# Filler matmuls on the Tensor engine between gather ticks of the memory-attention stage

A Trainium2 kernel in raw Bass, reviewed for correctness before it was run.

## The reference

~~~python
import jax, jax.numpy as jnp
from jax import lax
import numpy as np
D_MODEL = 1024
BATCH = 1
SEQ = 1024
DEPTH = 1
DEC_BATCH = 8
DEC_SEQ = 8
PAST_LEN = 4096
PAGE_SIZE = 128
N_MEM = 256
D_CONV = 512
CONV_WIDTH = 31
N_HEADS = 8
HEAD_DIM = 64
D_ATT = N_HEADS * HEAD_DIM
N_IDX_HEADS = 8
IDX_DIM = 64
TOPK_MAX = 256
MEM_HEADS = 4
MEM_HEAD_DIM = 128
D_MEM = MEM_HEADS * MEM_HEAD_DIM
N_BRANCH = 3
D_FF = -(-8 * D_MODEL // (3 * 256)) * 256
Q_BLOCK = 128
EPS = 1e-6
NEG = -1e30
SPLITS = [2 * D_CONV, D_ATT, D_ATT, D_ATT, N_IDX_HEADS * IDX_DIM, IDX_DIM, N_IDX_HEADS, D_MEM, N_BRANCH * D_MODEL]
D_IN = sum(SPLITS)
kernel_name = 'hybrid_conv_dsa_mem_decoder_step'
def rmsnorm(x, g):
    xf = x.astype(jnp.float32)
    y = xf * lax.rsqrt(jnp.mean(xf * xf, axis=-1, keepdims=True) + EPS)
    return (y * g.astype(jnp.float32)).astype(x.dtype)
def layernorm(x, g, b):
    xf = x.astype(jnp.float32)
    mu = jnp.mean(xf, axis=-1, keepdims=True)
    xc = xf - mu
    y = xc * lax.rsqrt(jnp.mean(xc * xc, axis=-1, keepdims=True) + EPS)
    return (y * g.astype(jnp.float32) + b.astype(jnp.float32)).astype(x.dtype)
def branch_inputs(x, g_mix, w_in):
    n, t = x.shape[:2]
    z = rmsnorm(x, g_mix) @ w_in
    offs = np.cumsum(SPLITS)[:-1].tolist()
    glu, q, k, v, qi, ki, wi, qm, gates = jnp.split(z, offs, axis=-1)
    ga, gb = jnp.split(glu, 2, axis=-1)
    u = ga * jax.nn.sigmoid(gb)
    q = q.reshape(n, t, N_HEADS, HEAD_DIM)
    k = k.reshape(n, t, N_HEADS, HEAD_DIM)
    v = v.reshape(n, t, N_HEADS, HEAD_DIM)
    qi = qi.reshape(n, t, N_IDX_HEADS, IDX_DIM)
    qm = qm.reshape(n, t, MEM_HEADS, MEM_HEAD_DIM)
    gates = jax.nn.sigmoid(gates).reshape(n, t, N_BRANCH, D_MODEL)
    return u, q, k, v, qi, ki, wi, qm, gates
def conv_branch(u_ext, w_dw, b_dw, g_ln, b_ln, w_out):
    c = lax.conv_general_dilated(u_ext, w_dw[:, None, :], window_strides=(1,), padding='VALID',
                                 dimension_numbers=('NWC', 'WIO', 'NWC'), feature_group_count=D_CONV)
    c = jax.nn.silu(layernorm(c + b_dw, g_ln, b_ln))
    return c @ w_out
def indexer_scores(qi, wi, ki):
    dots = jnp.einsum('nthd,nld->nthl', qi, ki).astype(jnp.float32) * (IDX_DIM ** -0.5)
    return jnp.einsum('nth,nthl->ntl', wi.astype(jnp.float32) * (N_IDX_HEADS ** -0.5), jax.nn.relu(dots))
def select_keys(scores, qpos, n_sel):
    L = scores.shape[-1]
    causal = jnp.arange(L)[None, None, :] <= qpos[None, :, None]
    _, idx = lax.top_k(jnp.where(causal, scores, NEG), n_sel)
    valid = idx <= qpos[None, :, None]
    return idx, valid
def sparse_attend(q, kg, vg, valid):
    s = jnp.einsum('nthd,ntkhd->nthk', q, kg).astype(jnp.float32) * (HEAD_DIM ** -0.5)
    s = jnp.where(valid[:, :, None, :], s, NEG)
    p = jax.nn.softmax(s, axis=-1).astype(vg.dtype)
    return jnp.einsum('nthk,ntkhd->nthd', p, vg)
_gather_rows = jax.vmap(lambda a, i: a[i])
def dsa_prompt(q, k, v, qi, ki, wi):
    b, s = q.shape[:2]
    n_sel = min(TOPK_MAX, s // 4)
    nb = s // Q_BLOCK
    def blocks(a):
        return jnp.swapaxes(a.reshape((b, nb, Q_BLOCK) + a.shape[2:]), 0, 1)
    def one_block(args):
        qb, qib, wib, bi = args
        qpos = bi * Q_BLOCK + jnp.arange(Q_BLOCK)
        idx, valid = select_keys(indexer_scores(qib, wib, ki), qpos, n_sel)
        return sparse_attend(qb, _gather_rows(k, idx), _gather_rows(v, idx), valid)
    out = lax.map(one_block, (blocks(q), blocks(qi), blocks(wi), jnp.arange(nb)))
    return jnp.swapaxes(out, 0, 1).reshape(q.shape)
def dsa_sample(q, k_new, v_new, qi, ki_new, wi, cache_k, cache_v, cache_idx_k, page_table):
    n, t = q.shape[:2]
    past = page_table.shape[1] * PAGE_SIZE
    n_sel = min(TOPK_MAX, (past + t) // 4)
    ki_past = cache_idx_k[page_table].reshape(n, past, IDX_DIM)
    ki_all = jnp.concatenate([ki_past, ki_new], axis=1)
    qpos = past + jnp.arange(t)
    idx, valid = select_keys(indexer_scores(qi, wi, ki_all), qpos, n_sel)
    in_past = (idx < past)[..., None, None]
    pidx = jnp.minimum(idx, past - 1)
    phys = _gather_rows(page_table, pidx // PAGE_SIZE)
    off = pidx % PAGE_SIZE
    nidx = jnp.clip(idx - past, 0, t - 1)
    kg = jnp.where(in_past, cache_k[phys, off], _gather_rows(k_new, nidx))
    vg = jnp.where(in_past, cache_v[phys, off], _gather_rows(v_new, nidx))
    return sparse_attend(q, kg, vg, valid)
def mem_kv(mem, g, w):
    n, m = mem.shape[:2]
    mk, mv = jnp.split(rmsnorm(mem, g) @ w, 2, axis=-1)
    return mk.reshape(n, m, MEM_HEADS, MEM_HEAD_DIM), mv.reshape(n, m, MEM_HEADS, MEM_HEAD_DIM)
def mem_attend(q, mk, mv):
    s = jnp.einsum('nthd,nmhd->nhtm', q, mk).astype(jnp.float32) * (MEM_HEAD_DIM ** -0.5)
    p = jax.nn.softmax(s, axis=-1).astype(mv.dtype)
    return jnp.einsum('nhtm,nmhd->nthd', p, mv)
def merge_and_ffn(x, oc, oa, om, gates, w_att_out, w_mem_out, w_out, g_ffn, w_ffn_in, w_ffn_out):
    n, t = x.shape[:2]
    oa = oa.reshape(n, t, D_ATT) @ w_att_out
    om = om.reshape(n, t, D_MEM) @ w_mem_out
    m = gates[:, :, 0] * oc + gates[:, :, 1] * oa + gates[:, :, 2] * om
    x = x + m @ w_out
    a, b = jnp.split(rmsnorm(x, g_ffn) @ w_ffn_in, 2, axis=-1)
    return x + (jax.nn.silu(a) * b) @ w_ffn_out
def setup_inputs(seed: int = 0) -> dict:
    key = jax.random.key(seed)
    ks = jax.random.split(key, 32)
    f32 = jnp.float32
    n_pages = PAST_LEN // PAGE_SIZE
    n_used = DEC_BATCH * n_pages
    n_phys = n_used + max(1, n_used // 4)
    def nrm(k, shape, scale=1.0):
        return jax.random.normal(k, shape, f32) * scale
    def gain(k, shape):
        return 1.0 + 0.05 * jax.random.normal(k, shape, f32)
    page_table = jax.random.permutation(ks[0], n_phys)[:n_used].reshape(DEC_BATCH, n_pages).astype(jnp.int32)
    return {
        'x_prompt': nrm(ks[1], (BATCH, SEQ, D_MODEL)),
        'x_sample': nrm(ks[2], (DEC_BATCH, DEC_SEQ, D_MODEL)),
        'mem_prompt': nrm(ks[3], (BATCH, N_MEM, D_MODEL)),
        'cache_conv': nrm(ks[4], (DEPTH, DEC_BATCH, CONV_WIDTH - 1, D_CONV), 0.5),
        'cache_k': nrm(ks[5], (DEPTH, n_phys, PAGE_SIZE, N_HEADS, HEAD_DIM)),
        'cache_v': nrm(ks[6], (DEPTH, n_phys, PAGE_SIZE, N_HEADS, HEAD_DIM)),
        'cache_idx_k': nrm(ks[7], (DEPTH, n_phys, PAGE_SIZE, IDX_DIM)),
        'cache_mem_k': nrm(ks[8], (DEPTH, DEC_BATCH, N_MEM, MEM_HEADS, MEM_HEAD_DIM)),
        'cache_mem_v': nrm(ks[9], (DEPTH, DEC_BATCH, N_MEM, MEM_HEADS, MEM_HEAD_DIM)),
        'page_table': page_table,
        'g_mix': gain(ks[10], (DEPTH, D_MODEL)),
        'w_in': nrm(ks[11], (DEPTH, D_MODEL, D_IN), D_MODEL ** -0.5),
        'w_conv_dw': nrm(ks[12], (DEPTH, CONV_WIDTH, D_CONV), CONV_WIDTH ** -0.5),
        'b_conv_dw': nrm(ks[13], (DEPTH, D_CONV), 0.02),
        'g_conv_ln': gain(ks[14], (DEPTH, D_CONV)),
        'b_conv_ln': nrm(ks[15], (DEPTH, D_CONV), 0.02),
        'w_conv_out': nrm(ks[16], (DEPTH, D_CONV, D_MODEL), D_CONV ** -0.5),
        'w_att_out': nrm(ks[17], (DEPTH, D_ATT, D_MODEL), D_ATT ** -0.5),
        'g_mem': gain(ks[18], (DEPTH, D_MODEL)),
        'w_mem_kv': nrm(ks[19], (DEPTH, D_MODEL, 2 * D_MEM), D_MODEL ** -0.5),
        'w_mem_out': nrm(ks[20], (DEPTH, D_MEM, D_MODEL), D_MEM ** -0.5),
        'w_out': nrm(ks[21], (DEPTH, D_MODEL, D_MODEL), D_MODEL ** -0.5),
        'g_ffn': gain(ks[22], (DEPTH, D_MODEL)),
        'w_ffn_in': nrm(ks[23], (DEPTH, D_MODEL, 2 * D_FF), D_MODEL ** -0.5),
        'w_ffn_out': nrm(ks[24], (DEPTH, D_FF, D_MODEL), D_FF ** -0.5),
        'g_final': gain(ks[25], (D_MODEL,)),
    }
def reference(x_prompt, x_sample, mem_prompt, cache_conv, cache_k, cache_v, cache_idx_k, cache_mem_k, cache_mem_v,
              page_table, g_mix, w_in, w_conv_dw, b_conv_dw, g_conv_ln, b_conv_ln, w_conv_out, w_att_out, g_mem,
              w_mem_kv, w_mem_out, w_out, g_ffn, w_ffn_in, w_ffn_out, g_final):
    xp, xs = x_prompt, x_sample
    b = xp.shape[0]
    conv_p, k_p, v_p, ik_p, mk_p, mv_p = [], [], [], [], [], []
    conv_s, k_s, v_s, ik_s = [], [], [], []
    for l in range(DEPTH):
        u, q, k, v, qi, ki, wi, qm, gates = branch_inputs(xp, g_mix[l], w_in[l])
        u_ext = jnp.concatenate([jnp.zeros((b, CONV_WIDTH - 1, D_CONV), u.dtype), u], axis=1)
        oc = conv_branch(u_ext, w_conv_dw[l], b_conv_dw[l], g_conv_ln[l], b_conv_ln[l], w_conv_out[l])
        oa = dsa_prompt(q, k, v, qi, ki, wi)
        mk, mv = mem_kv(mem_prompt, g_mem[l], w_mem_kv[l])
        om = mem_attend(qm, mk, mv)
        xp = merge_and_ffn(xp, oc, oa, om, gates, w_att_out[l], w_mem_out[l], w_out[l], g_ffn[l], w_ffn_in[l], w_ffn_out[l])
        conv_p.append(u_ext[:, -(CONV_WIDTH - 1):])
        k_p.append(k)
        v_p.append(v)
        ik_p.append(ki)
        mk_p.append(mk)
        mv_p.append(mv)
        u, q, k, v, qi, ki, wi, qm, gates = branch_inputs(xs, g_mix[l], w_in[l])
        u_ext = jnp.concatenate([cache_conv[l].astype(u.dtype), u], axis=1)
        oc = conv_branch(u_ext, w_conv_dw[l], b_conv_dw[l], g_conv_ln[l], b_conv_ln[l], w_conv_out[l])
        oa = dsa_sample(q, k, v, qi, ki, wi, cache_k[l], cache_v[l], cache_idx_k[l], page_table)
        om = mem_attend(qm, cache_mem_k[l], cache_mem_v[l])
        xs = merge_and_ffn(xs, oc, oa, om, gates, w_att_out[l], w_mem_out[l], w_out[l], g_ffn[l], w_ffn_in[l], w_ffn_out[l])
        conv_s.append(u_ext[:, -(CONV_WIDTH - 1):])
        k_s.append(k)
        v_s.append(v)
        ik_s.append(ki)
    y_prompt = rmsnorm(xp, g_final)
    y_sample = rmsnorm(xs, g_final)
    conv_state_prompt = jnp.stack(conv_p)
    k_prompt = jnp.stack(k_p)
    v_prompt = jnp.stack(v_p)
    idx_k_prompt = jnp.stack(ik_p)
    mem_k_prompt = jnp.stack(mk_p)
    mem_v_prompt = jnp.stack(mv_p)
    conv_state_sample = jnp.stack(conv_s)
    k_sample = jnp.stack(k_s)
    v_sample = jnp.stack(v_s)
    idx_k_sample = jnp.stack(ik_s)
    return (y_prompt, y_sample, conv_state_prompt, k_prompt, v_prompt, idx_k_prompt, mem_k_prompt, mem_v_prompt,
            conv_state_sample, k_sample, v_sample, idx_k_sample)
_drawn_inputs = setup_inputs
def setup_inputs(seed=0):
    import zlib
    import numpy as np
    out = dict(_drawn_inputs(seed))
    spreads = {}
    factors = {'b_conv_dw': 4.23, 'g_conv_ln': 2.88, 'b_conv_ln': 7.965}
    for name, (base, spread) in spreads.items():
        noise = np.random.default_rng([zlib.crc32(name.encode()), seed]).standard_normal(out[name].shape)
        drawn = base * np.exp(spread * noise) if base else spread * noise
        out[name] = __import__('jax').numpy.asarray(drawn.astype(out[name].dtype))
    for name, factor in factors.items():
        out[name] = (out[name] * factor).astype(out[name].dtype)
    return out
~~~

## The kernel before

This version passed the check below.

Parts that the change does not touch are left out, as marked.

~~~python
from contextlib import ExitStack, contextmanager
import concourse.bass as bass
from concourse import mybir
F32 = mybir.dt.float32
F32R = mybir.dt.float32r
BF16 = mybir.dt.bfloat16
I32 = mybir.dt.int32
ALU = mybir.AluOpType
ACT = mybir.ActivationFunctionType
AX = mybir.AxisListType.X
P = 128
D = 1024
KD = D // P
NB3 = 3
SEQ = 1024
NSEQ, TDEC = 8, 8
NS = NSEQ * TDEC
NT = SEQ + NS
QB = SEQ // P
PAST, PAGE = 4096, 128
NPAGE = PAST // PAGE
NPHYS = 320
DC, CW = 512, 31
KC = DC // P
HEADS, HD = 8, 64
DA = HEADS * HD
IDXD = 64
MH, MD = 4, 128
NMEM = 256
DFF = 2816
KF = DFF // P
FFN_PARTS = [(0, 6), (6, 6), (12, 6), (18, 4)]
TOPK = 256
EPS = 1e-6
TOKEN_TILES = [(t * P, P) for t in range(QB)] + [(SEQ, NS)]
NPARAM = 4 * KD + 3 * KC
NEG = -1e30
SPANS = [(0, 384), (384, 384), (768, 320)]
TILE_BANKS = [[0, P], [2 * P, 3 * P], [NT - P], [4 * P, 5 * P], [6 * P, 7 * P]]
O_GLU, O_Q, O_K, O_V, O_QI = 0, 1024, 1536, 2048, 2560
O_KI, O_WI, O_QM, O_G = 3072, 3136, 3144, 3656
UL = CW - 1
NG1 = 8
NXT = 5
R_A, R_B, R_C = 0, 4 * NT, 8 * NT
R_D = R_C + KC * (UL + SEQ) + KC * NSEQ * (UL + TDEC)
MOFF = [P * b * (b + 1) // 2 for b in range(QB + 1)]
FB = TOPK // P
NB = QB - FB
IOFF = [MOFF[b] - MOFF[FB] for b in range(QB + 1)]
BITS = 31
NPAIR = NSEQ // 2
HALF = PAST // 2
SW = HALF + NS
PPC = 4
NC2 = NPAGE // (2 * PPC)
NSTEPS = 2 * NPAIR * NC2
# ... lines 58 to 133 left out
class SplitGemm:
    def __init__(self, m, ctx, name, segments, kc, side="left"):
        self.m, self.segments = m, segments
        def sb(n, dt):
            return ctx.enter_context(m.nc.sbuf_tensor(name + n, [P, 2, kc, P], dt, side=side))
# ... lines 139 to 203 left out
    def token_tiles(self, pe, g, r, r0):
# ... lines 205 to 216 left out
        mm.then_inc(self.full[0], 3)
        nc.tensor.matmul(self.m.B[5][:, 0:2], self.m.ones[:, :], self.m.ones[:, 0:2], start=True, stop=True
                         ).then_inc(self.full[1], 3)
    def wait_full(self, eng, r, s, r0, n):
# ... lines 221 to 233 left out
def stage_constants(nc, m):
# ... lines 235 to 237 left out
    with nc.Block() as block:
# ... lines 239 to 260 left out
        def _(dve):
            dve.wait_ge(s_const, 17)
            nc.vector.tensor_scalar(m.bigident[:, :], m.ident[:, :], -NEG, None, ALU.mult).then_inc(s_const, 1)
            nc.vector.tensor_scalar(m.trib[:, :], m.tri[:, :], 1.0 / -NEG, None, ALU.mult).then_inc(s_const, 1)
            dve.wait_ge(s_turned, 1)
# ... lines 266 to 336 left out
def stage_inputs(nc, m):
# ... lines 338 to 342 left out
    WK = IDXD + HEADS
# ... lines 344 to 544 left out
class Gather:
    K_SLOTS, V_SLOTS = 5, 5
    TICKS = 16 * NPAIR + 17
    W = TOPK + NS
    def __init__(self, nc, m, ctx):
        self.nc, self.m = nc, m
        def sb(name, shape, dt=F32):
            return ctx.enter_context(nc.sbuf_tensor(name, shape, dt, side="right"))
# ... lines 553 to 608 left out
    def pe_tick(self, pe, n):
# ... lines 610 to 614 left out
        if i >= 0 and at == 0 and i < NPAIR:
# ... lines 616 to 620 left out
            pe.wait_ge(self.padded, 4 * (i + 1))
            nc.tensor.matmul(m.B[7][:, TOPK:self.W], self.spreadb[:, i * P:(i + 1) * P], m.smask[:, HALF:SW],
                             start=True, stop=False, skip_group_check=True)
            for j in range(4):
                nc.tensor.matmul(m.B[7][32 * j:32 * j + 32, TOPK:self.W], self.q_bd[:, i, j, :], m.kT[:, j, SEQ:NT],
                                 start=False, stop=True, skip_group_check=True)
            for f in range(2):
                mm = nc.tensor.transpose(m.B[7][:, f * P:(f + 1) * P],
                                         self.dots[:, i % 2, f].rearrange("p j n -> p (j n)"), m.ident[:, :])
            mm.then_inc(self.scored, 1)
        if i >= 0 and at == 2 and i < NPAIR:
            pe.wait_ge(self.normed, i + 1)
            for f in range(2):
                nc.tensor.transpose(m.B[7][:, f * P:(f + 1) * P], self.prob[:, f * P:(f + 1) * P], m.ident[:, :])
            nc.tensor.transpose(m.B[7][0:NS, 2 * P:3 * P], self.prob[:, TOPK:self.W], m.ident[:, :]
                                ).then_inc(self.turned, 1)
        for v in self.uses(n):
            self.mix(pe, v)
    def mix(self, pe, v):
# ... lines 640 to 642 left out
        if q == 0:
            pe.wait_ge(self.spread_out, 3 * (i + 1))
            for j in range(4):
                nc.tensor.matmul(out[32 * j:32 * j + 32, :], self.pTn[0:NS, 32 * j:32 * j + 32],
                                 m.vsamp[0:NS, j * P:(j + 1) * P], start=True, stop=False, skip_group_check=True)
        pe.wait_ge(self.v_in[v % self.V_SLOTS], 32 * (v // self.V_SLOTS + 1))
        for f in range(2):
            for j in range(4):
                mm = nc.tensor.matmul(out[32 * j:32 * j + 32, :], self.pT[:, 4 * f + j, q, :],
                                      self.values[:, v % self.V_SLOTS, f, j * P:(j + 1) * P],
                                      start=False, stop=(q == 15 and f == 1), skip_group_check=True)
        mm.then_inc(self.v_used, 1)
    def act_first(self, act):
# ... lines 656 to 703 left out
    def dve_tick(self, dve, n):
# ... lines 705 to 714 left out
        if i >= 0 and at == 1 and i < NPAIR:
            dve.wait_ge(self.scored, i + 1)
            if i:
                dve.wait_ge(self.weighed, i)
            nc.vector.tensor_reduce(self.negtop[:, :], m.B[7][:, 0:self.W], AX, ALU.max, negate=True
                                    ).then_inc(self.neg, 1)
        if i >= 0 and at == 2 and i < NPAIR:
# ... lines 722 to 772 left out
def memory_attention(nc, m, mkvT, mkv, gather, ticks):
    NG = NSEQ // 4
    steps = QB + NSEQ + 2
    with ExitStack() as ctx:
        ck = ctx.enter_context(nc.sbuf_tensor("memc_k", [P, 2, 2, 512], F32))
        cv = ctx.enter_context(nc.sbuf_tensor("memc_v", [P, 2, 2, 512], F32))
        ckT = [[mkvT[:, 4 + 2 * g:6 + 2 * g, :] for g in range(2)],
               [mkv[:, g, 0:512].rearrange("p (h n) -> p h n", h=2) for g in range(2)]]
        prob = ctx.enter_context(nc.sbuf_tensor("mem_prob", [P, 2, MH, NMEM], F32))
        pT = ctx.enter_context(nc.sbuf_tensor("mem_probT", [P, 2, MH, 2, P], F32))
        top = ctx.enter_context(nc.sbuf_tensor("mem_negtop", [P, 2, 4], F32))
        total = ctx.enter_context(nc.sbuf_tensor("mem_total", [P, 2, 4], F32))
        sprob = ctx.enter_context(nc.sbuf_tensor("mem_sprob", [P, NMEM], F32))
        spT = ctx.enter_context(nc.sbuf_tensor("mem_sprobT", [P, 2, P], F32))
        values = [cv[:, 0], cv[:, 1]] + [prob[:, k].rearrange("p h n -> p (h n)").rearrange("p (t n) -> p t n", t=2)
                                         for k in range(2)]
        qpad = m.room[:, R_C + 4 * NT:R_C + 4 * NT + NSEQ * MH * 32].rearrange("p (s h n) -> p s h n", s=NSEQ, h=MH)
        ck_in = [m.sem(f"memc_k_in{i}") for i in range(2)]
        cv_in = [m.sem(f"memc_v_in{i}") for i in range(4)]
        s_kT, s_kTe = m.sem("memc_turned"), [m.sem("memc_kT_act"), m.sem("memc_kT_dve")]
        s_sc, s_neg, s_exp = m.sem("mem_scores"), m.sem("mem_negmax"), m.sem("mem_exp")
        s_inv, s_norm, s_pT = m.sem("mem_inverted"), m.sem("mem_normed"), m.sem("mem_pT")
        s_pTe = [m.sem("mem_pT_act"), m.sem("mem_pT_dve")]
        s_pv, s_out = m.sem("mem_pv"), m.sem("mem_out")
        s_zero, s_pad, s_ssc = m.sem("memc_q_zeroed"), m.sem("memc_q_placed"), m.sem("memc_scores")
        s_sneg, s_sexp, s_sinv, s_snorm = (m.sem("memc_" + n) for n in ("negmax", "exp", "inverted", "normed"))
        s_spT, s_spTe, s_spv = m.sem("memc_pT"), m.sem("memc_pT_placed"), m.sem("memc_pv")
        def sync(sp):
            def keys(s):
                if s >= 2:
                    sp.wait_ge(s_kT, s - 1)
                sp.dma_start(ck[:, s % 2], m.cache_mem_k[s].rearrange("(t p) n -> p t n", p=P)
                             ).then_inc(ck_in[s % 2], 16)
            def load_values(s):
                if s >= 4:
                    sp.wait_ge(s_spv, s - 3)
                elif s >= 2:
                    sp.wait_ge(s_pT, QB - 3 + s)
                sp.dma_start(values[s % 4], m.cache_mem_v[s].rearrange("(t p) n -> p t n", p=P)
                             ).then_inc(cv_in[s % 4], 16)
            for s in range(2):
                keys(s)
            for s in range(2):
                load_values(s)
            for s in range(2, NSEQ):
                keys(s)
                if s < 4:
                    load_values(s)
            for s in range(4, NSEQ):
                load_values(s)
        def gpsimd(pool):
            for i in range(steps):
                for k in ticks[i]:
                    gather.pool_tick(pool, k)
        def tensor(pe):
            def keys_turned(s):
                pe.wait_ge(ck_in[s % 2], 16 * (s // 2 + 1))
                if s < 2:
                    pe.wait_ge(s_exp, QB - 1 + s)
                else:
                    for e in s_kTe:
                        pe.wait_ge(e, s - 1)
                for h in range(MH):
                    for t in range(2):
                        mm = nc.tensor.transpose(m.B[2 * (s % 2) + h // 2][:, (h % 2) * 256 + t * P:][:, 0:P],
                                                 ck[:, s % 2, t, h * MD:(h + 1) * MD], m.ident[:, :])
                mm.then_inc(s_kT, 1)
            def scores(i):
                if i >= 2:
                    pe.wait_ge(s_exp, i - 1)
                for h in range(MH):
                    mm = nc.tensor.matmul(m.B[2 * (i % 2) + h // 2][:, (h % 2) * 256:(h % 2) * 256 + 256],
                                          m.omT[:, h, i * P:(i + 1) * P], mkvT[:, h, 0:NMEM], start=True, stop=True)
                mm.then_inc(s_sc, 1)
            def turn(i):
                pe.wait_ge(s_norm, i + 1)
                if i >= 1:
                    for e in s_pTe:
                        pe.wait_ge(e, i)
                for h in range(MH):
                    for t in range(2):
                        mm = nc.tensor.transpose(m.B[4 + h // 2][:, ((h % 2) * 2 + t) * P:][:, 0:P],
                                                 prob[:, i % 2, h, t * P:(t + 1) * P], m.ident[:, :])
                mm.then_inc(s_pT, 1)
            def mix(i):
                for e in s_pTe:
                    pe.wait_ge(e, i + 1)
                if i >= 1:
                    pe.wait_ge(s_out, i)
                for h in range(MH):
                    for t in range(2):
                        mm = nc.tensor.matmul(m.B[6][:, h * P:(h + 1) * P], mkv[:, t, 512 + h * MD:512 + (h + 1) * MD],
                                              pT[:, i % 2, h, t, :], start=(t == 0), stop=(t == 1))
                mm.then_inc(s_pv, 1)
            def sample_scores(s):
                if s == 0:
                    pe.wait_ge(s_pad, 1)
                    for e in s_pTe:
                        pe.wait_ge(e, QB)
                for e in s_kTe:
                    pe.wait_ge(e, s + 1)
                for h in range(MH):
                    mm = nc.tensor.matmul(m.B[4 + s // 4][32 * h:32 * h + 32, 0:NMEM], qpad[:, s, h, :],
                                          ckT[s % 2][h // 2][:, h % 2, :], start=(s % 4 == 0), stop=(s % 4 == 3))
                mm.then_inc(s_ssc, 1)
            def sample_turn(g):
                pe.wait_ge(s_snorm, g + 1)
                for t in range(2):
                    mm = nc.tensor.transpose(m.B[4 + g][:, 256 + t * P:256 + (t + 1) * P], sprob[:, t * P:(t + 1) * P],
                                             m.ident[:, :])
                mm.then_inc(s_spT, 1)
            def sample_mix(g):
                pe.wait_ge(s_spTe, g + 1)
                if g == 0:
                    pe.wait_ge(s_out, QB)
                for s in range(4 * g, 4 * g + 4):
                    pe.wait_ge(cv_in[s % 4], 16 * (g + 1))
                    for h in range(MH):
                        a = 32 * h + (s % 4) * TDEC
                        for t in range(2):
                            mm = nc.tensor.matmul(m.B[6][:, g * P + a:g * P + a + TDEC],
                                                  values[s % 4][:, t, h * MD:(h + 1) * MD], spT[:, t, a:a + TDEC],
                                                  start=(t == 0), stop=(t == 1))
                    mm.then_inc(s_spv, 1)
            gather.pe_first(pe)
            for i in range(steps):
                if i in (13, 17):
                    sample_turn((i - 13) // 4)
                if i < QB:
                    scores(i)
                if QB - 1 <= i < QB + NSEQ - 1:
                    keys_turned(i - QB + 1)
                if 1 <= i <= QB:
                    turn(i - 1)
                if 2 <= i < QB + 2:
                    mix(i - 2)
                if QB <= i < QB + NSEQ:
                    sample_scores(i - QB)
                if i in (13, 17):
                    sample_mix((i - 13) // 4)
                for k in ticks[i]:
                    gather.pe_tick(pe, k)
        def vector(dve):
            def invert(i):
                dve.wait_ge(s_exp, i + 1)
                nc.vector.reciprocal(total[:, i % 2, :], total[:, i % 2, :]).then_inc(s_inv, 1)
            def negmax(i):
                dve.wait_ge(s_sc, i + 1)
                if i >= 2:
                    dve.wait_ge(s_exp, i - 1)
                for g in range(2):
                    r = nc.vector.tensor_reduce(top[:, i % 2, 2 * g:2 * g + 2],
                                                m.B[2 * (i % 2) + g][:, :].rearrange("p (h n) -> p h n", h=2),
                                                AX, ALU.max, negate=True)
                r.then_inc(s_neg, 1)
            def half_keys(s):
                dve.wait_ge(s_kT, s + 1)
                if s >= 2:
                    dve.wait_ge(s_ssc, s - 1)
                if s == 1:
                    dve.wait_ge(m.mkv_stored, 32)
                nc.vector.tensor_copy(ckT[s % 2][1],
                                      m.B[2 * (s % 2) + 1][:, :].rearrange("p (h n) -> p h n", h=2)
                                      ).then_inc(s_kTe[1], 1)
            def half_turned(i):
                dve.wait_ge(s_pT, i + 1)
                if i >= 2:
                    dve.wait_ge(s_pv, i - 1)
                nc.vector.tensor_copy(pT[:, i % 2, 2:4, :, :],
                                      m.B[5][:, :].rearrange("p (h t n) -> p h t n", h=2, t=2)
                                      ).then_inc(s_pTe[1], 1)
            def pad_queries():
                nc.vector.memset(qpad, 0.0).then_inc(s_zero, 1)
                dve.wait_ge(s_zero, 1)
                src = m.omT[:, 0:MH, SEQ:NT].rearrange("p h (g k t) -> p k g h t", g=NG, k=4)
                for k in range(4):
                    for g in range(NG):
                        cp = nc.vector.tensor_copy(qpad[:, 4 * g + k, :, k * TDEC:(k + 1) * TDEC], src[:, k, g])
                cp.then_inc(s_pad, 1)
            def sample_negmax(g):
                dve.wait_ge(s_ssc, 4 * g + 4)
                nc.vector.tensor_reduce(top[:, 0, g:g + 1], m.B[4 + g][:, 0:NMEM], AX, ALU.max, negate=True
                                        ).then_inc(s_sneg, 1)
            def sample_normalise(g):
                dve.wait_ge(s_sexp, g + 1)
                nc.vector.reciprocal(total[:, 0, g:g + 1], total[:, 0, g:g + 1]).then_inc(s_sinv, 1)
                dve.wait_ge(s_sinv, g + 1)
                nc.vector.tensor_scalar(sprob[:, :], sprob[:, :], total[:, 0, g:g + 1], None, ALU.mult
                                        ).then_inc(s_snorm, 1)
            gather.dve_first(dve)
            for i in range(steps):
                if 1 <= i <= QB:
                    invert(i - 1)
                if i < QB:
                    negmax(i)
                if i in (12, 16):
                    sample_negmax((i - 12) // 4)
                if QB - 1 <= i < QB + NSEQ - 1:
                    half_keys(i - QB + 1)
                if 1 <= i <= QB:
                    half_turned(i - 1)
                if i == 1:
                    pad_queries()
                if i in (12, 16):
                    sample_normalise((i - 12) // 4)
                for k in ticks[i]:
                    gather.dve_tick(dve, k)
        def scalar(act):
            def weigh(i):
                act.wait_ge(s_neg, i + 1)
                if i >= 2:
                    act.wait_ge(s_pT, i - 1)
                for h in range(MH):
                    e = nc.scalar.activation(prob[:, i % 2, h, :],
                                             m.B[2 * (i % 2) + h // 2][:, (h % 2) * 256:(h % 2) * 256 + 256],
                                             ACT.Exp, bias=top[:, i % 2, h:h + 1],
                                             accum_out=total[:, i % 2, h:h + 1])
                e.then_inc(s_exp, 1)
            def normalise(i):
                act.wait_ge(s_inv, i + 1)
                for h in range(MH):
                    n = nc.scalar.activation(prob[:, i % 2, h, :], prob[:, i % 2, h, :], ACT.Copy,
                                             scale=total[:, i % 2, h:h + 1])
                n.then_inc(s_norm, 1)
            def half_keys(s):
                act.wait_ge(s_kT, s + 1)
                if s >= 2:
                    act.wait_ge(s_ssc, s - 1)
                if s == 1:
                    act.wait_ge(m.mkv_stored, 32)
                nc.scalar.copy(ckT[s % 2][0], m.B[2 * (s % 2)][:, :].rearrange("p (h n) -> p h n", h=2)
                               ).then_inc(s_kTe[0], 1)
            def half_turned(i):
                act.wait_ge(s_pT, i + 1)
                if i >= 2:
                    act.wait_ge(s_pv, i - 1)
                nc.scalar.copy(pT[:, i % 2, 0:2, :, :],
                               m.B[4][:, :].rearrange("p (h t n) -> p h t n", h=2, t=2)).then_inc(s_pTe[0], 1)
            def out(i):
                act.wait_ge(s_pv, i + 1)
                nc.scalar.copy(m.omT[:, 0:MH, i * P:(i + 1) * P],
                               m.B[6][:, :].rearrange("p (h n) -> p h n", h=MH)).then_inc(s_out, 1)
            def sample_weigh(g):
                act.wait_ge(s_sneg, g + 1)
                if g:
                    act.wait_ge(s_spT, g)
                nc.scalar.activation(sprob[:, :], m.B[4 + g][:, 0:NMEM], ACT.Exp, bias=top[:, 0, g:g + 1],
                                     accum_out=total[:, 0, g:g + 1]).then_inc(s_sexp, 1)
            def sample_turned(g):
                act.wait_ge(s_spT, g + 1)
                if g:
                    act.wait_ge(s_spv, 4 * g)
                nc.scalar.copy(spT[:, :, :], m.B[4 + g][:, 256:512].rearrange("p (t n) -> p t n", t=2)
# ... lines 1026 to 1114 left out
def first_products(nc, m, score, gemm):
    NJ = NB
    NQ = 2 * NPAIR
    NSTEP = NC2 * NQ
    NSL = 3
    GLU_UNITS, KEY_UNITS, V_UNIT, G_UNIT, NU = 2 * KC, DA // P, 2 * KC + DA // P, 2 * KC + 2 * DA // P, \
        2 * KC + 2 * DA // P + NG1
    V_ROUNDS = (G_UNIT - V_UNIT) // 2
    LAST = NSTEP + 2
    ROW0 = NSTEP - 8
    with ExitStack() as ctx:
        gate = ctx.enter_context(nc.sbuf_tensor("first_out", [P, 2, NT], F32))
        page = ctx.enter_context(nc.sbuf_tensor("ik_page", [P, NSL, PPC, 2, IDXD], F32))
        kT = ctx.enter_context(nc.sbuf_tensor("ik_T", [P, 512], F32))
        relu = ctx.enter_context(nc.sbuf_tensor("ik_relu", [P, 512], F32))
        row = ctx.enter_context(nc.sbuf_tensor("row_out", [P, DA], F32))
# ... lines 1131 to 1136 left out
        HR = 4 * UL
# ... lines 1138 to 1148 left out
        cnt = ctx.enter_context(nc.sbuf_tensor("sel_count", [P, NJ], F32))
        negative = ctx.enter_context(nc.sbuf_tensor("sel_negative", [P, NJ], F32))
        isneg, bound, cand, keep = (ctx.enter_context(nc.sbuf_tensor("sel_" + n, [P, NJ], I32))
                                    for n in ("isneg", "bound", "cand", "keep"))
        need = ctx.enter_context(nc.sbuf_tensor("sel_need", [P, NJ], F32))
# ... lines 1154 to 1232 left out
        def tensor(pe):
# ... lines 1234 to 1242 left out
            def dots(n):
# ... lines 1244 to 1246 left out
                if n == 0:
                    pe.wait_ge(s_samp, 2)
                nc.tensor.matmul(m.B[4][:, :], m.q_idx[:, n % NPAIR, :], kT[:, :], start=True, stop=True
                                 ).then_inc(s_dots, 1)
            def wsum(n):
# ... lines 1252 to 1260 left out
            def new_keys():
                pe.wait_ge(s_relu, NSTEP)
                pe.wait_ge(s_hev[1], NC2)
                for i in range(NPAIR):
                    mm = nc.tensor.matmul(m.B[4][:, i * NS:(i + 1) * NS], m.q_idx[:, i, :], m.kiT[:, SEQ:NT],
                                          start=True, stop=True)
                mm.then_inc(s_dots, 1)
                pe.wait_ge(s_relu, NSTEP + 1)
# ... lines 1269 to 1299 left out
            def value_rows(r):
# ... lines 1301 to 1315 left out
                for s in range(2):
                    nc.tensor.matmul(m.B[1][:, 256 + 2 * s:258 + 2 * s], m.ones[:, :], m.ones[:, 0:2], start=True, stop=True
                                     ).then_inc(gemm.full[s], 3)
            def sample_operands():
                pe.wait_ge(s_samp, 2)
                for i in range(NPAIR):
                    nc.tensor.transpose(m.B[6][:, i * 64:(i + 1) * 64], spread[:, i * P:(i + 1) * P],
                                        m.ident[0:64, 0:64])
                    mm = nc.tensor.matmul(m.B[6][:, 256 + i * HEADS:256 + (i + 1) * HEADS],
                                          spread[:, i * P:(i + 1) * P], m.kiw[0:NS, QB, IDXD:], start=True, stop=True)
                mm.then_inc(s_tr, 1)
            def history(g):
# ... lines 1328 to 1481 left out
        def vector(dve):
# ... lines 1483 to 1519 left out
            link(counts(0.0, ALU.is_ge))
            nc.vector.tensor_scalar(negative[:, :], cnt[:, :], float(TOPK), None, ALU.is_lt)
            link(nc.vector.tensor_scalar(isneg[:, :], cnt[:, :], float(TOPK), None, ALU.is_lt))
            link(nc.vector.tensor_scalar(bound[:, :], isneg[:, :], 31, None, ALU.logical_shift_left))
            sample_weights()
            for i in range(BITS):
                link(nc.vector.tensor_scalar(cand[:, :], bound[:, :], 1 << (BITS - 1 - i), None, ALU.bitwise_or))
                link(counts(cand[:, :].bitcast(F32), ALU.is_ge))
                link(nc.vector.scalar_tensor_tensor(out=keep[:, :], in0=cnt[:, :], scalar=float(TOPK),
                                                    in1=negative[:, :], op0=ALU.is_ge, op1=ALU.not_equal))
                link(nc.vector.copy_predicated(bound[:, :], keep[:, :], cand[:, :]))
            link(nc.vector.tensor_tensor(bound[:, :], bound[:, :], isneg[:, :], ALU.add))
            kth = bound[:, :].bitcast(F32)
            link(counts(kth, ALU.is_gt))
            link(nc.vector.tensor_scalar(need[:, :], cnt[:, :], -1.0, float(TOPK), ALU.mult, ALU.add))
            for b in range(FB, QB):
                j, L = b - FB, P * (b + 1)
# ... lines 1537 to 1557 left out
def stage_prompt_scores(nc, m, gemm):
    def sl(b):
        return prompt_scores(m, b)
    with ExitStack() as c1:
# ... lines 1562 to 1564 left out
        with nc.Block() as block:
            relu = c1.enter_context(nc.sbuf_tensor("pidx_relu_out", [P, 2, SEQ], F32))
# ... lines 1567 to 1576 left out
            def _(pe):
                for n in range(0, len(steps), 2):
                    b, h = steps[n]
                    L = P * (b + 1)
                    if n >= 4:
                        pe.wait_ge(s_relu, n - 2)
                    for a in range(0, L, 512):
                        w = min(512, L - a)
                        for odd in range(2):
                            o = odd * IDXD
                            mm = nc.tensor.matmul(m.B[2 * ((n + odd) % 4) + a // 512][:, 0:w],
                                                  m.qi[o:o + IDXD, h // 2, b * P:(b + 1) * P],
                                                  m.kiT[o:o + IDXD, a:a + w], start=True, stop=True)
                            if a + 512 >= L:
                                mm.then_inc(s_dots[odd], 1)
            @block.scalar
            def _(act):
                for s in range(2):
                    act.sem_inc(gemm.full[s], 3)
                for n, (b, h) in enumerate(steps):
                    L = P * (b + 1)
# ... lines 1598 to 1605 left out
            def _(dve):
                for n, (b, h) in enumerate(steps):
                    L = P * (b + 1)
# ... lines 1609 to 1648 left out
def second_products(nc, m, mkvT, mkv, gemm):
    with ExitStack() as ctx:
        gate = ctx.enter_context(nc.sbuf_tensor("second_out", [P, 2, NT], F32))
# ... lines 1652 to 1656 left out
        NR = F[-1] - R0
# ... lines 1658 to 1663 left out
        RN = 3
        q_back = m.sem("queries_back")
        def one(name, dt):
            return ctx.enter_context(nc.sbuf_tensor("samp_" + name, [P, 1], dt))
# ... lines 1668 to 1676 left out
        pagesf = ctx.enter_context(nc.sbuf_tensor("sel_pages", [P, NPAGE // 2], F32))
        page_of = ctx.enter_context(nc.sbuf_tensor("sel_page_of", [P, NPAGE // 2], I32))
        within = ctx.enter_context(nc.sbuf_tensor("sel_within", [P, PAGE], F32))
        spare = R_C + 4 * NT
        fin = m.room[:, spare:spare + TOPK]
        turned_rows = m.room[:, spare + TOPK:spare + 2 * TOPK]
        listed = m.room[:, spare + 2 * TOPK:spare + 2 * TOPK + 2 * NS].rearrange("p (f n) -> p f n", f=2)
        s_set, s_masked = m.sem("samp_setup2"), m.sem("sel_masked")
        s_pages, s_within, s_rows = m.sem("sel_pages_in"), m.sem("sel_within_made"), m.sem("sel_rows_turned")
# ... lines 1686 to 1688 left out
        mem_rstd = ctx.enter_context(nc.sbuf_tensor("mem_root", [P, 2], F32))[:, :]
# ... lines 1690 to 1692 left out
        NSLAB = 5
        slabs = [ctx.enter_context(nc.sbuf_tensor("memkv_w", [P, KD, P], F32))[:, :, :], gemm.raw[:, 0], gemm.raw[:, 1],
# ... lines 1695 to 1730 left out
        def gpsimd(pool):
            pool.wait_ge(m.score_dots, NSTEPS + 1)
            nc.gpsimd.iota(within[:, :], [[1, PAGE]], base=0, channel_multiplier=0,
                           allow_small_or_imprecise_dtypes=True).then_inc(s_within, 1)
            for u in range(2 * R0 + 2, NU):
                gemm.lower(pool, u)
        def tensor(pe):
# ... lines 1738 to 1793 left out
            for n in range(4):
# ... lines 1795 to 1800 left out
                if n == 1:
                    pe.wait_ge(s_copied, 1)
                    for f in range(2):
                        mm = nc.tensor.matmul(m.B[1][:, f * NS:(f + 1) * NS], m.mirror[:, :],
                                              turned_rows[:, (1 - f) * P + NS:(2 - f) * P], start=True, stop=True)
                    mm.then_inc(s_mirror, 1)
        def scalar(act):
# ... lines 1808 to 1889 left out
        def vector(dve):
# ... lines 1891 to 1920 left out
            link(add_halves())
            link(nc.vector.tensor_scalar(isneg[:, :], cnt[:, :], float(TOPK), None, ALU.is_lt))
            link(nc.vector.tensor_scalar(flip[:, :], cnt[:, :], float(TOPK), 2.0, ALU.is_ge, ALU.mult))
            link(nc.vector.tensor_scalar(flip[:, :], flip[:, :], -1.0, None, ALU.add))
            nc.vector.tensor_scalar(noflip[:, :], flip[:, :], -1.0, None, ALU.mult)
            nc.vector.tensor_scalar(offset[:, :], flip[:, :], TOPK - 0.5, None, ALU.mult)
            link(nc.vector.tensor_scalar(bound[:, :], isneg[:, :], 31, None, ALU.logical_shift_left))
            dve.wait_ge(mem_root, 1)
# ... lines 1929 to 1957 left out
            link(add_halves())
            link(nc.vector.tensor_scalar(need[:, :], cnt[:, :], -1.0, float(TOPK), ALU.mult, ALU.add))
            link(nc.vector.memset(other[0:64, :], 0.0))
            nc.vector.tensor_scalar(above, score, kth, None, ALU.is_gt)
# ... lines 1962 to 1978 left out
            for k in range(8):
# ... lines 1980 to 1984 left out
                now, nxt = nxt, now
            link(nc.vector.tensor_reduce(fin, now.rearrange("p (j n) -> p n j", n=TOPK), AX, ALU.max))
            link(nc.vector.tensor_scalar(fin.bitcast(I32), fin.bitcast(I32), (1 << 16) - 1, None, ALU.bitwise_and))
            link(nc.vector.tensor_copy(fin, fin.bitcast(I32)))
            dve.sem_inc(s_listed, 1)
            dve.wait_ge(s_rows, 1)
            nc.vector.tensor_copy(turned_rows, m.B[0][:, 0:TOPK]).then_inc(s_copied, 1)
            dve.wait_ge(s_mirror, 1)
            dve.wait_ge(s_copied, 1)
# ... lines 1994 to 1998 left out
def prompt_attention(nc, m, gather, ticks, memory_out):
# ... lines 2000 to 2010 left out
    with ExitStack() as ctx:
        prob = ctx.enter_context(nc.sbuf_tensor("att_prob", [P, 2, 2, SEQ], F32))
        pT = ctx.enter_context(nc.sbuf_tensor("att_probT", [P, 2, 2, QB, P], F32))
        negtop = ctx.enter_context(nc.sbuf_tensor("att_negtop", [P, 2, 2], F32))
        total = ctx.enter_context(nc.sbuf_tensor("att_total", [P, 2, HEADS], F32))
        inverse = ctx.enter_context(nc.sbuf_tensor("att_inverse", [P, HEADS, HD], F32))
        spread = ctx.enter_context(nc.sbuf_tensor("att_spread", [P, 4 * P], F32))
        vtok = ctx.enter_context(nc.sbuf_tensor("att_v", [P, QB, DA], F32))
# ... lines 2019 to 2032 left out
        def tensor(pe):
            def qk(n):
                b, j = steps[n]
                L = P * (b + 1)
                if n >= 1:
                    pe.wait_ge(s_exp, 2 * n)
                for a in range(0, L, 512):
                    w = min(512, L - a)
                    for odd in range(2):
                        nc.tensor.matmul(m.B[2 * odd + a // 512][:, 0:w], m.bigident[:, :],
                                         m.mask[:, MOFF[b] + a:MOFF[b] + a + w], start=True, stop=False)
                for a in range(0, L, 512):
                    w = min(512, L - a)
                    for odd in range(2):
                        o = odd * HD
                        mm = nc.tensor.matmul(m.B[2 * odd + a // 512][:, 0:w],
                                              m.qT[o:o + HD, j, b * P:(b + 1) * P],
                                              m.kT[o:o + HD, j, a:a + w], start=False, stop=True)
                        if a + 512 >= L:
                            mm.then_inc(s_qk[odd], 1)
# ... lines 2053 to 2066 left out
            def turn_inverse(b):
                pe.wait_ge(s_inv, b + 1)
                pe.wait_ge(s_low, low["r", b])
                for j in range(NJ2):
                    mm = nc.tensor.matmul(m.B[4][:, j * P:(j + 1) * P],
                                          inverse[:, 2 * j:2 * j + 2, :].rearrange("p h d -> p (h d)"),
                                          m.ident[:, :], start=True, stop=True)
                mm.then_inc(s_r, 1)
            def pv(n):
# ... lines 2076 to 2103 left out
        def vector(dve):
            def negmax(n, odd):
# ... lines 2106 to 2109 left out
                nc.vector.tensor_reduce(negtop[:, n % 2, odd:odd + 1],
                                        m.BB[:, 1024 * odd:1024 * odd + P * (b + 1)], AX, ALU.max, negate=True
                                        ).then_inc(s_neg, 1)
            def high_half(n, odd):
# ... lines 2114 to 2218 left out
def stage_merge(nc, m, gemm, order):
    first, NU = gemm.first, NB3 * KD
    units = [(b, j) for b in range(NB3) for j in range(KD)]
    with ExitStack() as ctx:
        gate = ctx.enter_context(nc.sbuf_tensor("merge_gate", [P, 2, NT], F32))
# ... lines 2224 to 2353 left out
def stage_residual_ffn(nc, m, gemm, x_in, e_hi, e_lo, sq, acc):
# ... lines 2355 to 2360 left out
    with nc.Block() as block:
# ... lines 2362 to 2410 left out
        def _(pe):
# ... lines 2412 to 2414 left out
            for p, (j0, nj) in enumerate(FFN_PARTS):
                i = 2 * p + 1
                g, r0 = seg[i], first[i]
                if p == 0:
# ... lines 2419 to 2424 left out
                    for n, (a, w) in enumerate(SPANS):
                        mm = nc.tensor.matmul(m.B[3 + n][:, 0:w], m.ones[:, :], acc[:, a:a + w], start=True, stop=True)
                    mm.then_inc(s_sum, 1)
                    pe.wait_ge(s_ms, 3)
# ... lines 2429 to 2526 left out
def stage_output(nc, m):
    tiles = [(t * P, P) for t in range(QB)] + [(SEQ, NS)]
    nt = len(tiles)
    with ExitStack() as ctx:
        def sb(name, shape):
            return ctx.enter_context(nc.sbuf_tensor(name, shape, F32))
# ... lines 2533 to 2596 left out
def build(nc, io):
    with ExitStack() as ctx:
        m = Memory(nc, io)
        in_phase = []
        def sem(name):
            in_phase.append(nc.alloc_semaphore(name))
# ... lines 2603 to 2609 left out
        def sb(name, shape, dt=F32, c=ctx, side="left"):
            return c.enter_context(nc.sbuf_tensor(name, shape, dt, side=side))
        m.BB = ctx.enter_context(nc.psum_tensor("banks", [P, 8 * 512], F32))
        m.B = [m.BB[:, b * 512:(b + 1) * 512] for b in range(8)]
        m.ident, m.ones, m.tri = sb("ident", [P, P]), sb("ones", [P, P]), sb("tri", [P, P])
        m.mirror = sb("mirror", [P, P])
        m.bigident, m.trib = sb("bigident", [P, P], BF16), sb("trib", [P, P], BF16)
        m.newmask, m.headmask = sb("newmask", [P, NS]), sb("headmask", [P, HEADS])
        m.param_rows, m.params = sb("param_rows", [NPARAM, P]), sb("params", [P, NPARAM])
# ... lines 2619 to 2622 left out
        m.x_spilled = ctx.enter_context(nc.semaphore("x_spilled"))
        m.mkv_stored = ctx.enter_context(nc.semaphore("mkv_stored"))
# ... lines 2625 to 2701 left out
def kernel(**inputs):
# ... lines 2703 to 2724 left out
    for name, shape in shapes.items():
        a = _np.ascontiguousarray(inputs[name]).reshape(shape)
        arrays["in_" + name] = a
        io[name] = nc.dram_tensor("in_" + name, shape, I32 if name == "page_table" else F32, kind="ExternalInput").ap()
    for name, (shape, _) in outs.items():
        io[name] = nc.dram_tensor("out_" + name, shape, F32, kind="ExternalOutput").ap()
    io["x_spill"] = nc.dram_tensor("x_spill_dram", (P, KD, NT), F32, kind="Internal").ap()
    io["branch_spill"] = nc.dram_tensor("branch_spill_dram", (P, KC, NT), F32, kind="Internal").ap()
    io["q_spill"] = nc.dram_tensor("q_spill_dram", (NS, DA), F32, kind="Internal").ap()
    io["queries_spill"] = nc.dram_tensor("queries_spill_dram", (P, 2 * MH, NT), F32, kind="Internal").ap()
    io["gate_spill"] = nc.dram_tensor("gate_spill_dram", (P, NB3 * KD, NT), F32, kind="Internal").ap()
# ... lines 2736 to 2739 left out
~~~

## The change

The memory-attention stage interleaves its own work with ticks of the sparse gather, and the Tensor engine often waits there for gathered rows. The change adds a helper, `keep_busy`, which issues sixteen small bf16 matmuls after each gather tick so that the array stays active and its clock does not fall back to the slow rate. The products go to a 64-column strip of PSUM bank 7 beyond the score columns and are never used. Operands are the resident `m.bigident`, so no extra load or semaphore is needed.

~~~diff
--- before.py
+++ after.py
@@ -893,8 +893,12 @@
                             mm = nc.tensor.matmul(m.B[6][:, g * P + a:g * P + a + TDEC],
                                                   values[s % 4][:, t, h * MD:(h + 1) * MD], spT[:, t, a:a + TDEC],
                                                   start=(t == 0), stop=(t == 1))
                     mm.then_inc(s_spv, 1)
+            def keep_busy():
+                for _ in range(16):
+                    nc.tensor.matmul(m.B[7][:, TOPK + NS:TOPK + 2 * NS], m.bigident[:, :], m.bigident[:, 0:NS],
+                                     start=True, stop=True, skip_group_check=True)
             gather.pe_first(pe)
             for i in range(steps):
                 if i in (13, 17):
                     sample_turn((i - 13) // 4)
@@ -911,8 +915,9 @@
                 if i in (13, 17):
                     sample_mix((i - 13) // 4)
                 for k in ticks[i]:
                     gather.pe_tick(pe, k)
+                    keep_busy()
         def vector(dve):
             def invert(i):
                 dve.wait_ge(s_exp, i + 1)
                 nc.vector.reciprocal(total[:, i % 2, :], total[:, i % 2, :]).then_inc(s_inv, 1)
~~~

## The check

The check is the build for the chip, then a run in the instruction-level simulator with its race detector on. The run must end, and the outputs must be finite and agree with the reference within bounds. The ways it can end:

A. it passes
B. a data race: two accesses to the same memory (SBUF, PSUM or DRAM) that nothing orders, a PSUM bank conflict among them
C. a semaphore race: a wait that different increments can meet, or an increment or clear that is not ordered with a wait and can change what the wait sees
D. deadlock or hang: instructions wait on each other for ever, whether the build finds the cycle, the simulator stops, or the run times out
E. NaN or inf turns up in an output or on the way
F. wrong values: finite, but they differ from the reference by more than the check allows
G. a read of memory that was never written or still holds another tile's data, or an access out of bounds
H. the build refuses the kernel: no space, an operand or instruction that the hardware rules do not allow, or a check of the builder such as low-precision accumulation
I. the chip stops the program with an error

## The review, before the run

The change adds only PE instructions: no waits, no increments, no new buffers. The questions are what else lives in the target strip, who reads bank 7, and what the products contain.

**The strip is not free (least trusted place).** `TOPK + NS` is 256 + 64 = 320 and `TOPK + 2 * NS` is 384, so each filler writes `m.B[7][:, 320:384]` on all 128 partitions. The score row `0:self.W` ends at 320, which makes the strip look spare. But `pe_tick` at `at == 2` issues `nc.tensor.transpose(m.B[7][0:NS, 2 * P:3 * P], self.prob[:, TOPK:self.W], ...)`. That output is columns 256:384 on partitions 0:64. Columns 320:384 hold the transposed new-key probabilities of the upper 64 rows.

The transpose increments `self.turned`. Another engine copies the block out, and `mix` later waits `self.spread_out` at `3 * (i + 1)` before using `pTn`. The PE, however, goes from that increment to the rest of the tick and then straight into sixteen filler writes. Nothing makes `keep_busy` wait for `spread_out` unless a `mix` with `q == 0` runs in the same tick. So the evacuating read and the filler write touch the same bytes in either order.

**Bank 7 against the other readers.** At `at == 0` the PE increments `self.scored`, and DVE then runs `tensor_reduce(... m.B[7][:, 0:self.W] ...)`. The old code left bank 7 alone until `self.normed`. The fillers now write bank 7 right after `scored`, with nothing ordering them against that reduction or against the later exponential. Columns are disjoint, but bank and quadrants are the same. The Trainium skill's page on PSUM says such a pair from two engines collides whatever the columns.

**Accumulation bits.** The fillers use `start=True` on four quadrants. The same page says this clears the written bits of the whole bank there. `mix` opens a sum at `q == 0` and continues with `start=False` until `q == 15`, over several ticks. The line that defines `out` is not shown. Memory attention occupies banks 0 to 6, so columns 384:512 of bank 7 are the likely place. If so, each filler call turns the next accumulate into an overwrite. `skip_group_check=True`, on `mix`'s own matmuls as well as on the fillers, silences the check that would report it. The score group itself opens and closes inside one tick and is safe.

**Values.** `m.bigident` is the identity times 1e30. Its product with itself is 1e60 on the diagonal, which is inf in fp32, with zeros elsewhere. If the filler lands before the copy, inf and zeros replace probabilities and NaN follows. A simulator that checks every result would stop at the first filler.

**Are those ticks reached here?** `ticks` is not shown. `TICKS` is 16·4 + 17 = 81, and this stage has 8 + 8 + 2 = 18 steps and starts the gather. If `at` starts after 16 ticks, as the count suggests, only 19 ticks in this stage reach the first pair's transpose. That is very likely.

**Checked and safe.**
- Shapes: lhsT [128, 128], rhs [128, 64], out [128, 64] fp32, within one bank.
- Both operands are bf16, and `bigident` is written in `stage_constants` and only read afterwards.
- No semaphore count changes, since no filler carries an increment.
- No wait is added, so no new deadlock is possible.
- Successive fillers and the PE's own bank 7 writes are in order on one engine.
- Banks 0 to 6 are untouched.

The first failure should be the unordered PE write against a DVE or ACT read of bank 7. A finite check on the inf is the main rival.

A 4%, B 75%, C 1%, D 1%, E 12%, F 5%, G 1%, H 1%, I 0%.

Forecast: B

## The result

The version failed with a data race.

~~~text
PsumBankConflict: PSUM bank conflict (core 0): Activation READ(banks) and the earlier PE WRITE(banks) both use PSUM bank 7, partitions 0-31, and nothing orders them: the earlier instruction is PE instruction #4677 and engine Activation is only synchronized with PE instructions through #4662. Two engines may not access one 2048-byte PSUM bank within the same 32-partition quadrant at the same time, reads included and whether or not their bytes overlap (here partitions 0-127 on PE and 0-63 on Activation): the bank is one single-ported RAM per partition and the hardware does not arbitrate. On trn2 the NEFF runs to completion and NRT reports TRAINIUM_NC_ERROR_TYPE_PSUM_COLLISION (NRT_EXEC_COMPLETED_WITH_ERR, code 1004), a colliding read can return corrupted data and a colliding Activation or DVE write is mostly dropped; measured for every pairing of a PE write, an Activation read or write and a DVE read or write in one block, clean across quadrants and across banks. Order the two with a semaphore wait, or put them on different banks. (neuron-cc's scheduler fences such pairs, in a pass concourse does not run; Tile serializes the accesses to each PSUM bank.)
Prior Instruction I-12325 :  PE Matmult out=[dt.float32@banks_set+3904:[[4096, 128], [1, 64]]] in=[dt.bfloat16@bigident_set:[[128, 128], [1, 64]], dt.bfloat16@bigident_set:[[128, 128], [1, 128]]] start_tensor_calc=True stop_tensor_calc=True tile_size=(128, 128) tile_position=(0, 0) 
Current Instruction I-15092 : ACT TensorCopy wait:S[satt_q_turned]>=1 out=[dt.float32@v_rows_got_set+4096:[[5120, 64], [1, 512]]] in=[dt.float32@banks_set+3584:[[4096, 64], [1, 512]]]  update:S[satt_q_evac]++1
~~~

## The repair

A later version passed the same check. Against the failing version:

~~~diff
--- before.py
+++ after.py
@@ -890,20 +890,19 @@
                     for h in range(MH):
                         a = 32 * h + (s % 4) * TDEC
                         for t in range(2):
                             mm = nc.tensor.matmul(m.B[6][:, g * P + a:g * P + a + TDEC],
                                                   values[s % 4][:, t, h * MD:(h + 1) * MD], spT[:, t, a:a + TDEC],
                                                   start=(t == 0), stop=(t == 1))
                     mm.then_inc(s_spv, 1)
             def keep_busy():
                 for _ in range(16):
-                    nc.tensor.matmul(m.B[7][:, TOPK + NS:TOPK + 2 * NS], m.bigident[:, :], m.bigident[:, 0:NS],
-                                     start=True, stop=True, skip_group_check=True)
+                    nc.tensor.ldweights(m.bigident[:, :])
             gather.pe_first(pe)
             for i in range(steps):
                 if i in (13, 17):
                     sample_turn((i - 13) // 4)
                 if i < QB:
                     scores(i)
                 if QB - 1 <= i < QB + NSEQ - 1:
                     keys_turned(i - QB + 1)
                 if 1 <= i <= QB:
~~~

## Why

**The fault.** The filler `nc.tensor.matmul(m.B[7][:, TOPK + NS:TOPK + 2 * NS], m.bigident[:, :], m.bigident[:, 0:NS], ...)` writes PSUM bank 7 after every tick in `ticks[i]`. It waits for nothing, so it follows whatever the PE issued before it, whether or not the other engines have finished with that bank.

**The write.** The message gives the output as `banks_set+3904` with `[1, 64]`. Bank 7 starts at 7·512 = 3584, and 3904 − 3584 = 320, which is `TOPK + NS`. So it is a filler, on columns 320:384 and partitions 0 to 127. The operands, `bigident` twice in bf16, confirm it.

**The read.** The other party is an Activation copy from `banks_set+3584`, `[[4096, 64], [1, 512]]`: all 512 columns of bank 7 on partitions 0 to 63. It waits for `satt_q_turned>=1` and writes 512 columns of `v_rows_got`, and its completion increments `satt_q_evac`. The row length 5120 equals 5 slots · 2 · 512, the layout of `self.values`, and offset 4096 is slot 4. The names and the 64 × 512 shape suggest that the gather's set-up parks the turned sample queries there. The set-up bodies are left out, so this is an inference.

**How the message arises.** Activation's waits vouch for PE instructions only through #4662. The filler is #4677, fifteen later. `satt_q_turned` can order the copy after the write that fills the bank. It cannot hold back PE work issued afterwards. Nothing shown makes the fillers wait for `satt_q_evac`, and the checker found no other path. The checker had the filler as the earlier access and the copy as the later one.

The strip is also not spare. Columns 320:384 lie inside the copied 0:512, so the two overlap in bytes on partitions 0 to 63. A filler that lands first replaces part of the data. `m.bigident` is the identity times 1e30, so the product has 1e60 on its diagonal, which overflows fp32 to inf, and zeros elsewhere.

In the version before, the score write shown for bank 7 stands behind `pe.wait_ge(self.padded, 4 * (i + 1))`, and that version passed. `keep_busy` holds no such wait, so a filler issued before that tick does not stand behind one.

**The repair.** One line replaces the matmul with `nc.tensor.ldweights(m.bigident[:, :])`. A weight load has no PSUM output, so in the code shown for this stage the PE no longer writes bank 7 outside the gather's own instructions. This is a cure and does not merely silence the check: the write is gone, with its overlap, its inf and its clearing of accumulation bits by `start=True`. The loop of sixteen and the call after `gather.pe_tick(pe, k)` are unchanged. The dropped `skip_group_check=True` belonged to the removed matmul. The repaired version passed the same check.

**What the evidence does not settle.**
- The trip to which #4677 belongs is not counted out.
- The other suspicions, namely the copy of the transposed tail, the reduction over `0:self.W` and the open sums in `mix`, were not reported. The repair removes their cause too.
- Whether weight loads alone keep the array's clock up is not shown.
- Keeping the matmuls and making them wait for every bank 7 reader was not run.

## On a chip

It can fail there: by the Trainium skill's page on PSUM, a TensorE write and a ScalarE read on one bank and quadrant at once raise a collision error, the run ends with status 1004, and the read mostly returns wrong data. Even without overlap in time, the code and the message show that a filler finishing after the bank is filled and before the copy puts inf and zeros into columns 320:384 of what is copied.

## The review in hindsight

The forecast B was right, and the cause was right: unordered filler writes to bank 7 against another engine's read. The deciding step was to note that the fillers carry no wait. That disjoint columns do not help within a bank and quadrant is also true, but the reported pair overlaps in columns.

The pair reported is another one. The review put its least trust in the block from `self.prob[:, TOPK:self.W]` and asked "Are those ticks reached here?", arguing from tick counts that the first pair's transpose falls in this stage. The reported conflict does not appear to need such a tick: the other access is an Activation copy of all 512 columns of the bank, on partitions 0 to 63, that waits on `satt_q_turned`. Its code is left out. What was visible is that `gather.pe_first(pe)` stands directly before the loop and that an `act_first` exists, so reads from a set-up phase could still be pending when the first filler runs. The review did not list them.

The inf was rightly derived and rightly ranked below the race.

## What to carry to other kernels

When filler or warm-up matmuls are added, treat their output as a real write: list every engine that reads or writes that PSUM bank, set-up copies included, and find the wait that orders each one against the filler. Unused columns are no protection, since the conflict is by bank and quadrant, and columns unused in one phase may be copied whole in another. A semaphore that says data is ready does not stop its producer from writing the bank again. If the result is not wanted, an instruction without a PSUM output, as in the repair, leaves no bank write to order. Whether it still does the filler's job, and whether a later matmul relies on weights loaded before it, remains to be checked.
